# A change to a kernel

A Trainium2 kernel in raw Bass. Each change is traced through the code before it is run; then its result is given, and at the end why.

## The inputs

From the reference program:

~~~python
D_MODEL = 1024
BATCH = 1
SEQ = 256
DEPTH = 1
DEC_BATCH = 8
DEC_SEQ = 4
PAST_LEN = 256
PAGE_SIZE = 128
HEAD_DIM = 64
DSA_GROUPS = ((128, 1), (512, 4), (2048, 16))
DSA_HEADS = 4
DSA_BLOCK = 128
MOBA_HEADS = 4
MOBA_BLOCK = 256
MOBA_TOPK = 3
MOBA_Q_CHUNK = 64
ROT_DIM = HEAD_DIM // 4
ROPE_THETA = 500000.0
D_FF = -(-8 * D_MODEL // (3 * 256)) * 256
N_DSA_GROUPS = len(DSA_GROUPS)
DSA_WIDTH = N_DSA_GROUPS * DSA_HEADS * HEAD_DIM
DSA_OUT = DSA_HEADS * HEAD_DIM
MOBA_WIDTH = MOBA_HEADS * HEAD_DIM
W_IN_SPLITS = [DSA_WIDTH, 2 * DSA_WIDTH, 3 * DSA_WIDTH, 3 * DSA_WIDTH + MOBA_WIDTH,
               3 * DSA_WIDTH + 2 * MOBA_WIDTH, 3 * DSA_WIDTH + 3 * MOBA_WIDTH,
               3 * DSA_WIDTH + 3 * MOBA_WIDTH + D_MODEL]
W_IN_COLS = 3 * DSA_WIDTH + 3 * MOBA_WIDTH + 2 * D_MODEL
LN_EPS = 1e-5
ALPHA = (2 * DEPTH) ** 0.25
BETA = (8 * DEPTH) ** -0.25
kernel_name = "dilated_moba_gated_deepnorm_decoder_step"
_drawn_inputs = setup_inputs
def setup_inputs(seed: int = 0) -> dict:
    key = jax.random.key(seed)
    ks = jax.random.split(key, 24)
    f32 = jnp.float32
    nrm = lambda k, shape, s: jax.random.normal(k, shape, f32) * s
    n_pages = PAST_LEN // PAGE_SIZE
    n_used = DEC_BATCH * n_pages
    n_phys = n_used + max(1, n_used // 4)
    page_table = jax.random.permutation(ks[0], n_phys)[:n_used].reshape(DEC_BATCH, n_pages).astype(jnp.int32)
    lw = [min(w, PAST_LEN) for w, _ in DSA_GROUPS]
    return {
        'x_prompt': nrm(ks[1], (BATCH, SEQ, D_MODEL), 1.0),
        'x_sample': nrm(ks[2], (DEC_BATCH, DEC_SEQ, D_MODEL), 1.0),
        'cache_kv_a0': nrm(ks[3], (DEPTH, DEC_BATCH, lw[0], 2, DSA_HEADS, HEAD_DIM), 1.0),
        'cache_kv_a1': nrm(ks[4], (DEPTH, DEC_BATCH, lw[1], 2, DSA_HEADS, HEAD_DIM), 1.0),
        'cache_kv_a2': nrm(ks[5], (DEPTH, DEC_BATCH, lw[2], 2, DSA_HEADS, HEAD_DIM), 1.0),
        'cache_kv_b': nrm(ks[6], (DEPTH, n_phys, PAGE_SIZE, 2, MOBA_HEADS, HEAD_DIM), 1.0),
        'page_table': page_table,
        'c_prompt': nrm(ks[7], (BATCH, D_MODEL), 1.0),
        'c_sample': nrm(ks[8], (DEC_BATCH, D_MODEL), 1.0),
        'w_ada': nrm(ks[9], (DEPTH, D_MODEL, 6 * D_MODEL), 0.5 * D_MODEL ** -0.5),
        'b_ada': nrm(ks[10], (DEPTH, 6 * D_MODEL), 0.02),
        'w_in': nrm(ks[11], (DEPTH, D_MODEL, W_IN_COLS), D_MODEL ** -0.5),
        'w_pa': nrm(ks[12], (DEPTH, DSA_OUT, D_MODEL), DSA_OUT ** -0.5),
        'w_pb': nrm(ks[13], (DEPTH, MOBA_WIDTH, D_MODEL), MOBA_WIDTH ** -0.5),
        'w_o': nrm(ks[14], (DEPTH, D_MODEL, D_MODEL), BETA * D_MODEL ** -0.5),
        'ln1_g': 1.0 + nrm(ks[15], (DEPTH, D_MODEL), 0.02),
        'ln1_b': nrm(ks[16], (DEPTH, D_MODEL), 0.02),
        'w_up': nrm(ks[17], (DEPTH, D_MODEL, 2 * D_FF), D_MODEL ** -0.5),
        'w_down': nrm(ks[18], (DEPTH, D_FF, D_MODEL), BETA * D_FF ** -0.5),
        'ln2_g': 1.0 + nrm(ks[19], (DEPTH, D_MODEL), 0.02),
        'ln2_b': nrm(ks[20], (DEPTH, D_MODEL), 0.02),
    }
def setup_inputs(seed=0):
    import zlib
    import numpy as np
    out = dict(_drawn_inputs(seed))
    spreads = {}
    factors = {'cache_kv_b': 6.395, 'ln1_g': 7.707, 'ln1_b': 7.771, 'ln2_g': 8.014, 'ln2_b': 8.339}
    for name, (base, spread) in spreads.items():
        noise = np.random.default_rng([zlib.crc32(name.encode()), seed]).standard_normal(out[name].shape)
        drawn = base * np.exp(spread * noise) if base else spread * noise
        out[name] = __import__('jax').numpy.asarray(drawn.astype(out[name].dtype))
    for name, factor in factors.items():
        out[name] = (out[name] * factor).astype(out[name].dtype)
    return out
~~~

## The kernel

This version passes the check below. Parts that the changes do not touch are left out, as marked.

~~~python
import math
from contextlib import ExitStack
import concourse.bass as bass
from concourse import mybir
from concourse.alu_op_type import AluOpType as ALU
F32 = mybir.dt.float32
F32R = mybir.dt.float32r
ACT = mybir.ActivationFunctionType
D = 1024
KT = D // 128
PROMPT = 256
DEC_B, DEC_T = 8, 4
# ... lines 13 to 17 left out
E = 64
ROT = E // 4
# ... lines 20 to 27 left out
SCALE = E ** -0.5
# ... lines 29 to 45 left out
def ropetables():
# ... lines 47 to 52 left out
    for base in (0, E):
# ... lines 54 to 89 left out
C_MS = C_SIN + TOK
# ... lines 91 to 127 left out
KV_LOADS = 3 + N_PAGES
KV_PLACES = 8
K_PLACE = [(0, 0), (1, 0), (2, 0), (3, 0), (7, 0), (0, 1), (1, 1), (2, 1)]
N_POOL_STORES = 8
def block_at(t, blk):
    if isinstance(blk, int):
        return t[:, blk, :]
    return t[:, bass.ds(blk, 1), :].rearrange("p a t -> p (a t)")
ADA_BANK = (6, 7, 6, 7, 6, 7, 6, 7, 6, 7, 2, 7)
ADA_BUF = (0, 1, 2, 3, 4, 0, 1, 2, 3, 4, 2, 3, 4, 2, 3, 4, 2, 4, 2, 4, 3, 2)
N_ADA_LATE = 2
MIX_ADA = [range(N_ADA0 + (4 * m + 2) // 3, N_ADA0 + (4 * m + 6) // 3) for m in range(9)]
def ada_chunk(n):
    if ADA2 <= n < ADA2 + 2:
        return 22 + n - ADA2
    return None
def n_halves(n):
    if ada_chunk(n) is not None:
        return 0
    return 1 if n >= DOWN0 and (n - DOWN0) % 6 == 5 else 2
FIRST_HALF = [sum(n_halves(m) for m in range(n)) for n in range(DOWN0 + 13)]
N_ADA_BEFORE = [sum(ada_chunk(m) is not None for m in range(n)) for n in range(DOWN0 + 13)]
H_MIX, H_GATE, H_PAB, H_WO, H_UP, H_DOWN, H_END = (FIRST_HALF[n] for n in (MIX0, GATE0, PAB0, WO0, UP_FIRST, DOWN0, DOWN0 + 12))
ROPED = (0, 1, 2, 3, 4, 5, 9, 10)
class Count:
    def __init__(self, sem):
        self.sem, self.n = sem, 0
    def up(self, ins):
        ins.then_inc(self.sem, 1)
        self.n = self.n + 1
def q_blk(g, hp):
    return 2 * g + hp if g < 3 else 18 + hp
def k_blk(g, hp):
    return 6 + 2 * g + hp if g < 3 else 20 + hp
def v_blk(g, hp):
    return 12 + 2 * g + hp if g < 3 else 22 + hp
def gate_slot(g):
    return ([22, 23, 30, 31, 24, 25, 26, 27, 28, 29, 12, 13, 14, 15, 16, 17])[g]
GATES_EARLY = 3
UNITS = [(0, t, (h,)) for t in (1, 0) for h in range(4)] + [(1, t, (h, h + 1)) for t in (1, 0) for h in (0, 2)]
N_UNITS = len(UNITS)
def rows_before(u):
    return sum(len(heads) for _, _, heads in UNITS[:u])
def keys_of(u):
    br, t, _ = UNITS[u]
    return (3 if br == 0 else 1) * 128 * (t + 1)
def cols_of(u):
    return keys_of(u) * len(UNITS[u][2])
def scores_of(s):
    if 2 <= s < 10:
        return (s - 2, s - 1) if s % 2 == 0 else ()
    return (s - 2,) if 10 <= s < N_UNITS + 2 else ()
def scored_by(u):
    return u // 2 + 1 if u < 8 else u - 3
def groups_of(u):
    br, t, _ = UNITS[u]
    return (3,) if br else (2, 0, 1) if t and u % 2 else (0, 1, 2)
def score_col(u, i):
    br, t, _ = UNITS[u]
    return (768 if t else 512) * (u % 2) if br == 0 else 512 * i
def mask_col(u):
    br, t, _ = UNITS[u]
    if br == 0:
        return (C_MA1 + (0 if u % 2 else 256)) if t else C_MA0
    return C_MB1 if t else C_MB1 + 128
def turn_banks(u):
    return (5, 7) if u < 4 else (4, 5)
def build(nc, x_prompt, x_sample, cache_a, cache_rows, cache_b, page_table, c_prompt, c_sample, w_ada, b_ada, w_in,
          w_pa, w_pb, w_o, ln1_g, ln1_b, w_up, w_down, ln2_g, ln2_b, const,
          y_prompt, y_sample, kv_prompt, kv_sample):
    ctx = ExitStack()
    base = nc.sbuf_base if isinstance(nc.sbuf_base, int) else 0
    at = [(base + 63) // 64 * 64]
    def sb(name, shape, dt=F32, offset=None):
        size = 4
        for n in shape[1:]:
            size *= n
        if offset is None:
            offset = at[0]
            at[0] += (size + 31) // 32 * 32
        return nc.alloc_sbuf_tensor_at(name, list(shape), dt, offset=offset), offset
    xT, _ = sb("xT", [128, KT, TOK])
    act_hi, _ = sb("act_hi", [128, KT, TOK], F32R)
    act_lo, _ = sb("act_lo", [128, KT, TOK], F32R)
    raw, _ = sb("raw", [128, RAW, 2048])
    w_hi, _ = sb("w_hi", [128, SPLIT, 1024], F32R)
    w_lo, _ = sb("w_lo", [128, SPLIT, 1024], F32R)
    cst, _ = sb("cst", [128, C_END])
    qkvg, o_qkvg = sb("qkvg", [128, 32, TOK])
    kvin, o_kvin = sb("kvin", [128, 2, 6, 256])
    kT, o_kT = sb("kT", [128, 1664])
    qz, o_qz = sb("qz", [128, 4, 2, 4, 48])
    tok, o_tok = sb("tok", [128, 3, 2, 1024])
    tmp, o_tmp = sb("tmp", [128, 3840])
    o_tokens, o_otok = sb("o_tokens", [128, 2, 2, 256])
    q_rows, _ = sb("q_rows", [128, 4, 2, 128], F32, o_otok)
    mod, _ = sb("mod", [128, 48, 9])
    rowbuf, o_rowbuf = sb("rowbuf", [128, 2, 512])
    mod_t, _ = sb("mod_t", [128, 8, 9])
    c_z, _ = sb("c_z", [128, KT, 32])
    small, _ = sb("small", [128, 128])
    rows, _ = sb("rows", [64, 128], F32, o_tmp + 12288)
    pages, _ = sb("pages", [1, DEC_B * N_PAGES], mybir.dt.int32)
    x_tok, _ = sb("x_tok", [128, 3, D], F32, o_tok)
    s_msk, _ = sb("s_msk", [128, 832], F32, o_tmp)
    s_prb, _ = sb("s_prb", [128, 832], F32, o_tmp + 832 * 4)
    s_prbT, _ = sb("s_prbT", [128, 10, 128], F32, o_qz)
    kc_a, _ = sb("kc_a", [128, 2, 704], F32, o_kT)
    kc_b, _ = sb("kc_b", [128, 2, 704], F32, o_tmp)
    newk, _ = sb("newk", [128, 2, 4, SAMPLE], F32, o_kT + 2 * 704 * 4)
    assert 2 * 704 + 2 * 4 * SAMPLE <= 1664
    msk, _ = sb("msk", [128, 768], F32, o_tmp)
    prb, _ = sb("prb", [128, 2, 768], F32, o_tmp + 768 * 4)
    prbT, _ = sb("prbT", [128, 2, 768], F32, o_tmp + 3 * 768 * 4)
    oT_hi, _ = sb("oT_hi", [128, 4, TOK], F32R, o_kT)
    oT_lo, _ = sb("oT_lo", [128, 4, TOK], F32R, o_qz)
    assert 4 * TOK <= 2 * 832 and 4 * TOK <= 4 * 2 * 4 * 48
    f_hi, _ = sb("f_hi", [128, FT, TOK], F32R, o_qkvg)
    f_lo, _ = sb("f_lo", [128, FT, TOK], F32R, o_qkvg + FT * TOK * 4)
    assert o_qkvg + 2 * FT * TOK * 4 <= o_tok
    gain_rows, _ = sb("gain_rows", [96, D], F32R, o_tok)
    diag, _ = sb("diag", [128, KT, 128], F32, o_tok + 4 * D)
    stat_cols, _ = sb("stat_cols", [128, 3, 32], F32R, o_tok + 5 * 4 * D)
    stat_rows, _ = sb("stat_rows", [96, 128], F32R, o_tok + 5 * 4 * D + 512)
    gain_raw, _ = sb("gain_raw", [96, D], F32, o_tok + 2 * 4 * D)
    gain_hi, _ = sb("gain_hi", [96, D], F32R, o_tok + 3 * 4 * D)
    gain_lo, _ = sb("gain_lo", [96, D], F32R, o_tok + 4 * 4 * D)
    gain_cols, _ = sb("gain_cols", [128, KT])
    y_tok, _ = sb("y_tok", [128, 3, D], F32, o_tok + 2 * D * 4)
    silu_t, _ = sb("silu_t", [128, 2, TOK], F32, o_tmp)
    f_t, _ = sb("f_t", [128, 2, TOK], F32, o_tmp + 2 * TOK * 4)
    rstd, _ = sb("rstd", [128, TOK], F32, o_tmp + 4 * TOK * 4)
    h_t, _ = sb("h_t", [128, 2, TOK], F32, o_tmp + 5 * TOK * 4)
    k_early, _ = sb("k_early", [128, 6, 256], F32, o_qkvg + 24 * TOK * 4)
# ... lines 262 to 281 left out
    psum = nc.alloc_psum_tensor("psum", [128, 8, 512], F32)
# ... lines 283 to 291 left out
    acc_free = [sem("acc_free0"), sem("acc_free1")]
# ... lines 293 to 307 left out
    scored, maxed, exped, turned, prbT_a, prbT_b, pv_done, o_ready = (sem(n) for n in (
        "scored", "maxed", "exped", "turned", "prbT_a", "prbT_b", "pv_done", "o_ready"))
# ... lines 310 to 604 left out
    def unit_mm(pe, nb, slot, bank, rhs_ready=None, before=0):
# ... lines 606 to 654 left out
    def _(pe):
# ... lines 656 to 707 left out
        for m in range(9):
            for q in MIX_ADA[m]:
                ada_start(pe, q)
            for hh in range(2):
                nb = H_MIX + 2 * m + hh
                pe.wait_ge(acc_free[hh], m + 1)
# ... lines 714 to 716 left out
        for j in range(8):
# ... lines 718 to 720 left out
            if j == 1:
                pe.wait_ge(acc_free[0], 10)
                pe.wait_ge(acc_free[1], 10)
            for kind in range(2):
                bank = 2 * (1 - j % 2) + kind
                if kind == 0:
                    if g == 3:
                        pe.wait_ge(acc_free[hp], 10)
                    elif g == 0:
                        pe.wait_ge(acc_free[hp], 1)
# ... lines 731 to 776 left out
        def gate(g):
            pe.wait_ge(acc_free[g % 2], 10 + g // 2)
# ... lines 779 to 786 left out
        def sample_probs_turn():
            pe.wait_ge(prob_s, 2)
            for n, (c0, nc_) in enumerate(S_PIECES):
                mm = nc.tensor.transpose(psum[0:nc_, 5 + n // 4, 128 * (n % 4):128 * (n % 4) + 128],
                                         s_prb[:, c0:c0 + nc_], ident)
                if n in (3, 7, 9):
                    mm.then_inc(probT_turned, 1)
        def sample_new():
            pe.wait_ge(masked_s, 1)
            for g in range(4):
                mm = nc.tensor.matmul(psum[:, 7, 256 * (g // 3):256 * (g // 3) + 256], s_prbT[0:SAMPLE, 6 + g, :],
                                      tok[0:SAMPLE, 2, 1, 256 * g:256 * g + 256], start=(g == 0), stop=(g >= 2),
                                      skip_group_check=True)
            mm.then_inc(pv_s, 1)
        def sample_values(half):
            if half == 1:
                pe.wait_ge(masked_s, 2)
            for q in range(4):
                place, before = kv_place(4 * half + q, 1)
                pe.wait_ge(kv_in[place], 16 * KV_LOADS * (before + 1))
            for n, (tile, nr, br) in enumerate(((0, 128, 0), (1, 128, 0), (2, 128, 0), (5, 64, 0), (3, 128, 1), (4, 128, 1))):
                for q in range(4):
                    mm = nc.tensor.matmul(psum[32 * q:32 * q + 32, 7, 256 * br:256 * br + 256],
                                          s_prbT[0:nr, n, 32 * q:32 * q + 32], kv_tiles(4 * half + q, 1, tile)[0:nr, 0, :],
                                          start=(n == 0), stop=(n in (3, 5)), skip_group_check=True)
            mm.then_inc(pv_s, 1)
        def score(u, i, n):
            br, t, heads = UNITS[u]
            h, nk = heads[i], 128 * (t + 1)
            g, p0, c0 = groups_of(u)[n], E * (h % 2), score_col(u, i) + nk * n
            return nc.tensor.matmul(psum[:, 2 + c0 // 512, c0 % 512:c0 % 512 + nk],
                                    qkvg[p0:p0 + E, q_blk(g, h // 2), 128 * t:128 * t + 128],
                                    qkvg[p0:p0 + E, k_blk(g, h // 2), 0:nk], start=True, stop=True, skip_group_check=True)
        def prompt_scores(us):
            if us[0] >= 1:
                pe.wait_ge(maxed, rows_before(us[0]))
            u = us[0]
            if u < 4:
                score(u, 0, 2).then_inc(half_bank, 1)
                score(u + 1, 0, 1)
                score(u, 0, 0)
                pe.wait_ge(half_bank, u // 2 + 1)
                score(u + 1, 0, 0)
                score(u, 0, 1)
                mm = score(u + 1, 0, 2)
            elif u < 8:
                for n in range(3):
                    score(u, 0, n)
                    mm = score(u + 1, 0, n)
            else:
                for i in range(2):
                    mm = score(u, i, 0)
            mm.then_inc(scored, 1)
        def prompt_turn(u):
            pe.wait_ge(exped, rows_before(u + 1))
            if u == 0:
                pe.wait_ge(probT_s, 2)
            else:
                pe.wait_ge(prbT_a, u)
                pe.wait_ge(prbT_b, min(u, 4))
            for n in range(cols_of(u) // 128):
                mm = nc.tensor.transpose(psum[:, turn_banks(u)[n // 4], 128 * (n % 4):128 * (n % 4) + 128],
                                         prb[:, u % 2, 128 * n:128 * n + 128], ident)
            mm.then_inc(turned, 1)
        def prompt_values(u):
# ... lines 852 to 864 stand in the diff
                        n += 1
            mm.then_inc(pv_done, 1)
        def outputs_turn(br):
            for f in range(2):
                for t in range(2):
                    mm = nc.tensor.transpose(psum[:, 3 - br, 256 * f + 128 * t:256 * f + 128 * t + 128],
                                             o_tokens[:, t, br, 128 * f:128 * f + 128], ident)
            mm.then_inc(oT_turned, 1)
        for s in range(1, 16):
            if s + 2 < 16:
                gate(s + 2)
            if s == 2:
                pe.wait_ge(max_s, 2)
                prompt_scores(scores_of(s))
                sample_probs_turn()
            elif scores_of(s):
                prompt_scores(scores_of(s))
            if 3 <= s < N_UNITS + 3:
                prompt_turn(s - 3)
            if 4 <= s < N_UNITS + 4:
                prompt_values(s - 4)
            if s in (8, 13):
                sample_values(s // 13)
            if s == 11:
                sample_new()
            if s == 14:
                pe.wait_ge(o_ready, 8)
                pe.wait_ge(maxed, 16)
                outputs_turn(0)
        pe.wait_ge(own_added, 1)
        for f in range(4):
# ... lines 896 to 903 stand in the diff
            if h == 0:
                pe.wait_ge(oT_l, 2)
            if h == 1:
                pe.wait_ge(oT_l, 3)
            wh, wl = w_hi[:, nb % SPLIT, :], w_lo[:, nb % SPLIT, :]
            for m in range(4):
                n = 4 * h + m
                if n < 2:
                    pe.wait_ge(acc_free[n], 18)
                if n >= 4:
                    pe.wait_ge(gated_ready, n - 3)
                for k in range(2):
                    c = 512 * k + 128 * m
# ... lines 917 to 922 stand in the diff
            m = SUM_ORDER[n]
            pe.wait_ge(squared, n + 1)
            ones_mm(3, xT, m, False, n == KT - 1)
            mm = ones_mm(6, qkvg[:, 8:16, :], m, False, n == KT - 1)
            if n == KT - 1:
                mm.then_inc(sums_done, 1)
        def quarter_sums(first, last):
            pe.wait_ge(squared, last)
            for bank, src in ((4, xT), (5, qkvg[:, 8:16, :])):
                for q in range(last - first):
                    mm = nc.tensor.matmul(psum[32 * q:32 * q + 32, bank, 0:TOK], cst[:, C_W32:C_W32 + 32], src[:, SUM_ORDER[first + q], :],
                                          start=(first == 0), stop=(first > 0), skip_group_check=True)
            mm.then_inc(quarters_done, 1)
        def gather_quarters():
            pe.wait_ge(quarters_x, 1)
            ones_mm(3, part_sum, 0, True, False)
            pe.wait_ge(quarters_sq, 1)
            ones_mm(6, part_sum, 1, True, False)
        def wo_part(m, k):
            slot = (H_WO + m) % SPLIT
            wh, wl = part(w_hi, slot, False), part(w_lo, slot, False)
            mm = mm3(psum[:, WO_BANK[m], 0:TOK], wh[:, k, :], wl[:, k, :], act_hi[:, k, :], act_lo[:, k, :], k == 0, k == KT - 1)
            if k == KT - 1:
                mm.then_inc(half_used, 1)
        for m in range(2):
            pe.wait_ge(lo_ready, H_WO + m + 1)
            for k in range(4):
                pe.wait_ge(merged_lo, k + 1)
                wo_part(m, k)
        for k in range(4, KT):
            pe.wait_ge(merged_lo, k + 1)
            for m in range(2):
                wo_part(m, k)
        for m in range(2, KT):
            if m >= 4:
                pe.wait_ge(z_ready, m - 1)
            unit_mm(pe, H_WO + m, (H_WO + m) % SPLIT, WO_BANK[m])
            if m == SHIFT_BLOCKS:
                for k in range(SHIFT_BLOCKS):
                    pe.wait_ge(z_ready, k + 1)
                    mm = ones_mm(2, xT, k, k == 0, k == SHIFT_BLOCKS - 1)
                mm.then_inc(shift_done, 1)
            if m == 6:
                quarter_sums(0, 4)
                quarter_sums(4, IN_QUARTERS)
        gather_quarters()
        sums(6)
        sums(7)
        ada_start(pe, 20)
        ada_start(pe, 21)
        ada_ring(pe, ADA2)
        ada_ring(pe, ADA2 + 1)
        ada_turn(pe, 10)
        ada_turn(pe, 11)
        def first_up_pair():
            pe.wait_ge(z_ready, KT)
            pe.wait_ge(lo_ready, H_UP + 3)
            for k in range(KT):
                pe.wait_ge(h2_lo, H2_LO_AT[k])
                for q in range(3):
                    wh, wl = (part(w, (H_UP + q) % SPLIT, False) for w in (w_hi, w_lo))
                    mm = mm3(psum[:, UP_BANK[q], 0:TOK], wh[:, k, :], wl[:, k, :], act_hi[:, k, :], act_lo[:, k, :], k == 0, k == KT - 1)
                    if k == KT - 1:
                        mm.then_inc(half_used, 1)
            unit_mm(pe, H_UP + 3, (H_UP + 3) % SPLIT, UP_BANK[3])
# ... lines 988 to 1074 left out
    def _(act):
# ... lines 1076 to 1099 left out
        for q in (0, 2, 4):
            act.wait_ge(first_done, q + 1)
            nc.scalar.activation(qkvg[:, FIRST_BLK + q, :], psum[:, q, 0:TOK], ACT.Copy).then_inc(acc_free[0] if q == 0 else v_free, 1)
# ... lines 1103 to 1108 left out
                    ada_rows(ROWS_AT[m])
                if c in ROPED:
                    act.wait_ge(half_used, nb + 1)
                    nc.scalar.activation(qkvg[:, 2 * c + hh, :], psum[:, hh, 0:TOK], ACT.Copy).then_inc(evicted, 1)
                if nb + AHEAD < H_GATE + 2:
                    hi_static(act, nb + AHEAD)
        for j in range(8):
            act.wait_ge(tok_turned, 2 * j + 1)
            bank = 2 * (1 - j % 2)
            nc.scalar.activation(tok[:, 0:2, 1, 128 * j:128 * j + 128],
                                 psum[:, bank, 0:256].rearrange("p (t c) -> p t c", t=2), ACT.Copy)
            nc.scalar.activation(tok[0:SAMPLE, 2, 1, 128 * j:128 * j + 128], psum[0:SAMPLE, bank, 256:384],
                                 ACT.Copy).then_inc(v_tok, 1)
        def gate_copy(g):
            act.wait_ge(half_used, H_GATE + g + 1)
            if g == 0:
                act.wait_ge(tok_turned, 16)
            nc.scalar.activation(qkvg[:, gate_slot(g), :], psum[:, g % 2, 0:TOK], ACT.Copy).then_inc(acc_free[g % 2], 1)
        for i in range(16):
            act.wait_ge(kt_turned, i + 1)
            if i >= 4:
                act.wait_ge(scored_s, i // 4)
            nc.scalar.activation(keys_at(i % 4)[:, 0:384], psum[:, 4 + 2 * (i % 2), 0:384], ACT.Copy).then_inc(kt_x, 1)
            if i in (5, 7):
                hi_static(act, H_GATE + i // 2)
            if i in (5, 9, 13):
                gate_copy(i // 4 - 1)
            if i in (11, 13):
                hi_static(act, H_GATE + (i - 3) // 2)
        for br, (c0, c1) in enumerate(((0, 544), (544, 832))):
            act.wait_ge(max_s, br + 1)
            nc.scalar.activation(s_prb[:, c0:c1], s_msk[:, c0:c1], ACT.Exp, bias=small[:, 4 + br:5 + br], scale=SCALE,
                                 accum_out=small[:, 6 + br:7 + br]).then_inc(exp_s, 1)
        def softmax_exp(u):
            if u >= 2:
                act.wait_ge(turned, u - 1)
            if u == 0:
                act.wait_ge(probT_turned, 3)
            for i in range(len(UNITS[u][2])):
                r, n = rows_before(u) + i, keys_of(u)
                act.wait_ge(maxed, r + 1)
                nc.scalar.activation(prb[:, u % 2, i * n:i * n + n], msk[:, i * n:i * n + n], ACT.Exp,
                                     bias=small[:, 16 + r:17 + r], scale=SCALE, accum_out=small[:, 32 + r:33 + r]).then_inc(exped, 1)
        def prbT_copy(u):
            act.wait_ge(turned, u + 1)
            if u >= 2:
                act.wait_ge(pv_done, u - 1)
            n = min(512, cols_of(u))
            nc.scalar.activation(prbT[:, u % 2, 0:n], psum[:, turn_banks(u)[0], 0:n], ACT.Copy).then_inc(prbT_a, 1)
        def sigmoids(c0, c1):
            nc.scalar.activation(qkvg[:, c0:c1, :], qkvg[:, c0:c1, :], ACT.Sigmoid).then_inc(gate_ready, 1)
        hi_static(act, H_GATE + 6)
        for s in range(1, 16):
            if s + 2 < 16:
                gate_copy(s + 2)
                hi_static(act, H_GATE + s + 2 + AHEAD)
            if s == 2:
                for n0, n1, rows_n, turned_n in ((0, 3, 128, 1), (3, 4, 64, 1), (4, 6, 128, 2), (6, 8, SAMPLE, 2), (8, 10, SAMPLE, 3)):
                    act.wait_ge(probT_turned, turned_n)
                    c0 = 128 * (n0 % 4)
                    src = psum[0:rows_n, 5 + n0 // 4, c0:c0 + 128 * (n1 - n0)].rearrange("p (k c) -> p k c", c=128)
                    ins = nc.scalar.activation(s_prbT[0:rows_n, n0:n1, :], src, ACT.Copy)
                    if n1 in (8, 10):
                        ins.then_inc(probT_s, 1)
            if 2 <= s < N_UNITS + 2:
# ... lines 1174 to 1182 stand in the diff
                                 ACT.Copy).then_inc(oT_h, 1)
        oT_leading(0)
# ... lines 1185 to 1192 stand in the diff
        for h in range(4):
            hi_static(act, H_PAB + h + AHEAD)
            if h % 2 == 1:
                for m in range(2 * h - 2, 2 * h + 2):
                    act.wait_ge(merged, m + 1)
                    nc.scalar.activation(act_hi[:, m, :], qkvg[:, m, :], ACT.Copy).then_inc(merged_hi, 1)
        def square(m, ready, value):
            act.wait_ge(ready, value)
            nc.scalar.activation(qkvg[:, 8 + m, :], xT[:, m, :], ACT.Square).then_inc(squared, 1)
        for m in range(KT):
            if m < AHEAD:
                hi_static(act, H_WO + m + AHEAD)
            if m == SHIFT_BLOCKS:
                act.wait_ge(shift_done, 1)
                nc.scalar.activation(shift[:], psum[:, 2, 0:TOK], ACT.Copy, scale=float(KT // SHIFT_BLOCKS)).then_inc(shift_ready, 1)
            if m == 4:
                square(4, z_ready, 5)
                square(0, shifted, 5)
            if m == 5:
                square(1, shifted, 6)
                square(2, shifted, 7)
                square(3, shifted, 8)
                square(5, z_ready, 6)
            if m == 7:
                act.wait_ge(quarters_done, 2)
                nc.scalar.activation(part_sum[:, 0, :], psum[:, 4, 0:TOK], ACT.Copy).then_inc(quarters_x, 1)
                hi_static(act, H_UP + 3)
            if m >= 6:
                square(m, z_ready, m + 1)
            if 4 <= m < 7:
                hi_static(act, H_UP + m - 4)
        nc.scalar.activation(small[:, 70:71], cst[:, C_EPS:C_EPS + 1], ACT.Sqrt)
        act.wait_ge(sums_done, 1)
        nc.scalar.activation(off_sq[:], psum[:, 3, 0:TOK], ACT.Square).then_inc(off_ready, 1)
        nc.scalar.activation(off_mean[:], psum[:, 3, 0:TOK], ACT.Copy).then_inc(off_ready, 1)
        act.wait_ge(var_ready, 1)
        nc.scalar.activation(rstd[:], off_sq[:], ACT.Sqrt, bias=cst[:, C_EPS:C_EPS + 1]).then_inc(std_ready, 1)
        ada_rows(10)
        ada_rows(11)
        def h2_leading(m):
            act.wait_ge(h2_ready, m + 1)
            nc.scalar.activation(act_hi[:, m, 0:PROMPT], h2_t[:, m, 0:PROMPT], ACT.Identity,
                                 bias=mod[:, 24 + m, 0:1]).then_inc(h2_hi, 1)
        def h2_sample_leading(part_n, k0, k1):
            act.wait_ge(h2s_ready, part_n)
            nc.scalar.activation(act_hi[:, k0:k1, PROMPT:TOK], h2_t[:, k0:k1, PROMPT:TOK], ACT.Copy).then_inc(h2_hi, 1)
        h2_leading(0)
        h2_sample_leading(1, 0, 2)
        h2_leading(1)
        h2_leading(2)
        h2_sample_leading(2, 2, KT)
        for m in range(3, KT):
            h2_leading(m)
        def up_pair(j, k, i):
            for q in range(4):
                nb = j * 4 + (H_UP + q)
                if q < 2:
                    act.wait_ge(half_used, nb + 1)
                    if not isinstance(j, int) or j >= 1:
                        act.wait_ge(f_ready, j * 2 + (q - 1))
                    nc.scalar.activation(silu_t[:, q, :], psum[:, q, 0:TOK], ACT.Silu).then_inc(silu_ready, 1)
                if isinstance(j, int):
                    hi_static(act, nb + AHEAD)
                else:
# ... lines 1257 to 1294 left out
    def _(dve):
        V = nc.vector
        def link(ins):
            dve_link.up(ins)
# ... lines 1299 to 1362 left out
        for q in (1, 3, 5):
# ... lines 1364 to 1367 left out
            V.tensor_copy(qkvg[:, FIRST_BLK + q, :], psum[:, q, 0:TOK]).then_inc(acc_free[1] if q == 1 else v_free, 1)
        lo_static(dve, 10)
        lo_static(dve, 11)
        def rope_first(ru, hh, turn):
            dve.wait_ge(evicted, ru + 1)
            V.stream_shuffle(rope_t[:, hh, :], psum[:, hh, 0:TOK], SWAP).then_inc(acc_free[hh], 1)
            dve.wait_ge(acc_free[hh], turn + 1)
# ... lines 1375 to 1379 left out
        def queries_by_row(g):
            for hp in range(2):
                for h2 in range(2):
                    dst = qz[E * h2:E * h2 + E, g, hp, :, :].rearrange("p q (s c) -> p q s c", c=16)
                    dst = dst[:, :, 0:3:2, 8 * hp + 4 * h2:8 * hp + 4 * h2 + 4]
                    src = qkvg[E * h2:E * h2 + E, q_blk(g, hp), PROMPT:TOK].rearrange("p (s q t) -> p q s t", s=2, t=4)
                    ins = V.tensor_copy(dst, src)
            ins.then_inc(qz_ready, 1)
        dve.wait_ge(tables_in, 16)
        for m, c in enumerate(MIX_C):
            ru = 2 * ROPED.index(c) if c in ROPED else None
            for hh in range(2):
# ... lines 1392 to 1394 left out
                else:
                    dve.wait_ge(half_used, nb + 1)
                    V.tensor_copy(qkvg[:, 2 * c + hh, :], psum[:, hh, 0:TOK]).then_inc(acc_free[hh], 1)
# ... lines 1398 to 1402 left out
            if ROWS_AT.get(m) is not None:
                ada_add(ROWS_AT[m])
            if ru is not None:
                dve.wait_ge(roped, ru + 2)
            if m == 4:
                dve.wait_ge(qz_zero, 1)
            if m in (4, 5, 6):
                queries_by_row(m - 4)
            if m == 7:
                queries_by_row(3)
        for j in range(8):
            dve.wait_ge(tok_turned, 2 * j + 2)
            bank = 3 - 2 * (j % 2)
            V.tensor_copy(tok[:, 0:2, 0, 128 * j:128 * j + 128], psum[:, bank, 0:256].rearrange("p (t c) -> p t c", t=2))
            V.tensor_copy(tok[0:SAMPLE, 2, 0, 128 * j:128 * j + 128], psum[0:SAMPLE, bank, 256:384]).then_inc(k_tok, 1)
        dve.wait_ge(masks_in, 16)
        for i in range(16):
            dve.wait_ge(kt_turned, i + 1)
            if i >= 4:
                dve.wait_ge(scored_s, i // 4)
            V.tensor_copy(keys_at(i % 4)[:, 384:704], psum[:, 5 + 2 * (i % 2), 0:320]).then_inc(kt_y, 1)
            if i in (5, 7):
                lo_static(dve, H_GATE + i // 2)
            if i in (11, 13):
                lo_static(dve, H_GATE + (i - 3) // 2)
            if i == 9:
                dve.wait_ge(ada_mod, 10)
                gain, bias = (lnp[:, c:c + 8].unsqueeze(2).broadcast_to([128, 8, 9]) for c in (48, 56))
                link(V.tensor_tensor(mod_t[:, :, :], mod[:, 32:40, :], bias, ALU.mult))
                link(V.tensor_tensor(mod[:, 24:32, :], mod[:, 24:32, :], mod_t[:, :, :], ALU.add))
                link(V.tensor_tensor(mod[:, 32:40, :], mod[:, 32:40, :], gain, ALU.mult))
        dve.wait_ge(scored_s, 4)
        for j, (c0, c1, bank, o0) in enumerate(((0, 448, 2, 0), (448, 544, 3, 0), (544, 832, 3, 96))):
            ins = V.tensor_tensor_reduce(s_msk[:, c0:c1], psum[:, bank, o0:o0 + c1 - c0], cst[:, C_MS + c0:C_MS + c1],
                                         1.0, -3.0e38, ALU.add, ALU.max, small[:, j:j + 1])
            link(ins)
        link(V.tensor_tensor(small[:, 1:2], small[:, 0:1], small[:, 1:2], ALU.max))
        V.tensor_scalar(small[:, 4:5], small[:, 1:2], -SCALE, None, ALU.mult).then_inc(max_s, 1)
        V.tensor_scalar(small[:, 5:6], small[:, 2:3], -SCALE, None, ALU.mult).then_inc(max_s, 1)
        def softmax_max(u):
            br, t, heads = UNITS[u]
            dve.wait_ge(scored, scored_by(u))
            if u == 0:
                dve.wait_ge(probT_turned, 3)
            else:
                dve.wait_ge(exped, rows_before(u))
            n, m0 = keys_of(u), mask_col(u)
            for i in range(len(heads)):
                r = rows_before(u) + i
                src = psum[:, 2:5, :].rearrange("p b c -> p (b c)")[:, score_col(u, i):score_col(u, i) + n]
                link(V.tensor_tensor_reduce(msk[:, i * n:i * n + n], src, cst[:, m0:m0 + n], 1.0, -3.0e38, ALU.add, ALU.max,
                                            small[:, 112 + r:113 + r]))
                V.tensor_scalar(small[:, 16 + r:17 + r], small[:, 112 + r:113 + r], -SCALE, None, ALU.mult).then_inc(maxed, 1)
        def prbT_copy(u):
            n = cols_of(u)
            if n > 512:
                dve.wait_ge(turned, u + 1)
                if u >= 2:
                    dve.wait_ge(pv_done, u - 1)
                V.tensor_copy(prbT[:, u % 2, 512:n], psum[:, turn_banks(u)[1], 0:n - 512]).then_inc(prbT_b, 1)
        def out_copy(u):
            br, t, heads = UNITS[u]
            r0, r1 = rows_before(u), rows_before(u + 1)
            dve.wait_ge(exped, r1)
# ... lines 1467 to 1473 stand in the diff
            dve.wait_ge(pv_s, part + 1)
            if part == 0:
                dve.wait_ge(scored, scored_by(7))
            c = C_SELM + (0, 8, 4)[part]
            pick = cst[:, c:c + 4].unsqueeze(2).broadcast_to([128, 4, E])
            dst = min(part, 1)
            for br in range(2):
                ins = V.tensor_tensor(o_masked[:, dst, 256 * br:256 * br + 256].rearrange("p (j e) -> p j e", e=E),
                                      psum[:, 7, 256 * br:256 * br + 256].rearrange("p (j e) -> p j e", e=E), pick, ALU.mult)
            ins.then_inc(masked_s, 1)
            if part > 0:
                dve.wait_ge(masked_s, part + 1)
                ins = V.tensor_tensor(o_masked[:, 0, :], o_masked[:, 0, :], o_masked[:, 1, :], ALU.add)
                if part == 2:
                    ins.then_inc(own_added, 1)
                else:
                    link(ins)
        def oT_rest(br):
            dve.wait_ge(oT_h, 1 if br == 0 else 3)
            V.tensor_tensor(oT_lo[:, 2 * br:2 * br + 2, 0:PROMPT], psum[:, 3 - br, :].rearrange("p (k c) -> p k c", c=PROMPT),
                            oT_hi[:, 2 * br:2 * br + 2, 0:PROMPT].bitcast(F32), ALU.subtract).then_inc(oT_l, 1)
        for s in range(1, 16):
            if s == 1:
                dve.wait_ge(exp_s, 2)
                link(V.reciprocal(small[:, 10:12], small[:, 6:8]))
                for br, (c0, c1) in enumerate(((0, 544), (544, 832))):
                    V.tensor_scalar(s_prb[:, c0:c1], s_prb[:, c0:c1], small[:, 10 + br:11 + br], None, ALU.mult).then_inc(prob_s, 1)
                lo_static(dve, H_GATE + 6)
            if s + 2 < 16:
                lo_static(dve, H_GATE + s + 2 + AHEAD)
            if 2 <= s < N_UNITS + 2:
                softmax_max(s - 2)
            if 3 <= s < N_UNITS + 3:
# ... lines 1507 to 1522 stand in the diff
            V.tensor_tensor(act_lo[:, m, :], qkvg[:, m, :], act_hi[:, m, :].bitcast(F32), ALU.subtract).then_inc(merged_lo, 1)
        for h in range(4):
            dve.wait_ge(gate_ready, (2, 3, 4, 5)[h])
            for m in range(4):
                blk = 4 * (h // 2) + m
                if m < 3:
                    dve.wait_ge(pab_done, 3 * h + m + 1)
                else:
                    dve.wait_ge(half_used, H_PAB + h + 1)
                if h == 3:
                    dve.wait_ge(merged, m + 1)
                gate = qkvg[:, gate_slot(blk + 8 * (h % 2)), :]
                dst = gated[:, m, :] if h % 2 else qkvg[:, blk, :]
                V.tensor_tensor(dst, psum[:, PAB_BANK[m], 0:TOK], gate, ALU.mult).then_inc(gated_ready, 1)
            if h < 2:
                lo_static(dve, H_PAB + h + AHEAD)
            if h == 2:
                for m in range(4):
                    merged_rest(m)
        lo_static(dve, H_PAB + 2 + AHEAD)
        lo_static(dve, H_PAB + 3 + AHEAD)
        for m in range(4, KT):
            merged_rest(m)
        def residual(m, bank, gi, done):
            g3 = mod[:, 8 * gi + m, 1:9].unsqueeze(2).broadcast_to([128, DEC_B, DEC_T])
            t3 = h_t[:, m % 2, 0:SAMPLE].rearrange("p (b t) -> p b t", t=DEC_T)
            p3 = psum[:, bank, PROMPT:TOK].rearrange("p (b t) -> p b t", t=DEC_T)
            link(V.tensor_tensor(t3, p3, g3, ALU.mult))
            link(V.tensor_tensor(xT[:, m, PROMPT:TOK], xT[:, m, PROMPT:TOK], h_t[:, m % 2, 0:SAMPLE], ALU.add))
            V.scalar_tensor_tensor(xT[:, m, 0:PROMPT], psum[:, bank, 0:PROMPT], mod[:, 8 * gi + m, 0:1], xT[:, m, 0:PROMPT],
                                   ALU.mult, ALU.add).then_inc(done, 1)
        dve.wait_ge(x_scaled, 1)
        for m in range(KT):
            if m < KT - 1:
                dve.wait_ge(half_used, H_WO + m + 1)
            if m >= 4:
                dve.wait_ge(shifted, m - 3)
            if m == KT - 1:
                dve.wait_ge(quarters_done, 2)
                V.tensor_copy(part_sum[:, 1, :], psum[:, 5, 0:TOK]).then_inc(quarters_sq, 1)
                dve.wait_ge(half_used, H_WO + m + 1)
            residual(m, WO_BANK[m], 2, z_ready)
            lo_static(dve, H_WO + m + AHEAD)
        dve.wait_ge(off_ready, 1)
        V.tensor_tensor(off_sq[:], psum[:, 6, 0:TOK], off_sq[:], ALU.subtract).then_inc(var_ready, 1)
        def centre_pair(m):
            x2 = xT[:, m:m + 2, 0:PROMPT]
            dve_link.up(V.tensor_tensor(x2, x2, off_mean[:, 0:PROMPT].unsqueeze(1).broadcast_to([128, 2, PROMPT]), ALU.subtract))
        dve.wait_ge(off_ready, 2)
        centre_pair(0)
        dve.wait_ge(std_ready, 1)
        V.reciprocal(rstd[:], rstd[:]).then_inc(rstd_ready, 1)
        dve.wait_ge(rstd_ready, 1)
        dve.wait_ge(dve_link.sem, dve_link.n)
        def h2_scaled(m):
            V.scalar_tensor_tensor(h2_t[:, m, 0:PROMPT], xT[:, m, 0:PROMPT], mod[:, 32 + m, 0:1], rstd[:, 0:PROMPT],
                                   ALU.mult, ALU.mult).then_inc(h2_ready, 1)
        def h2_sample_rest(nth, k0, k1):
            dve.wait_ge(h2_hi, nth)
            V.tensor_tensor(act_lo[:, k0:k1, PROMPT:TOK], h2_t[:, k0:k1, PROMPT:TOK], act_hi[:, k0:k1, PROMPT:TOK].bitcast(F32),
                            ALU.subtract).then_inc(h2_lo, 1)
        def h2_rest(m):
            dve.wait_ge(h2_hi, H2_HI_AT[m])
            V.scalar_tensor_tensor(act_lo[:, m, 0:PROMPT], h2_t[:, m, 0:PROMPT], mod[:, 24 + m, 0:1], act_hi[:, m, 0:PROMPT].bitcast(F32),
# ... lines 1587 to 1688 left out
    def _(pool):
# ... lines 1690 to 1705 left out
        for h2 in range(2):
            pool.wait_ge(new_keys, 8 * h2 + 8)
            for g in range(4):
                for hp in range(2):
                    dst = q_rows[E * h2:E * h2 + E, g, hp, :].rearrange("p (q s c) -> p q s c", s=2, c=16)
                    src = qkvg[E * h2:E * h2 + E, q_blk(g, hp), PROMPT:TOK].rearrange("p (s q t) -> p q s t", s=2, t=4)
# ... lines 1712 to 1733 left out
        def step(ins):
            steps.up(ins)
# ... lines 1736 to 1782 left out
_OUTS = [(1, PROMPT, D), (DEC_B, DEC_T, D)] + \
        [(1, 1, min(w, PROMPT), 2, 4, E) for w in WIN] + [(1, 1, PROMPT, 2, 4, E)] + \
        [(1, DEC_B, b, 2, 4, E) for b in BUF] + [(1, DEC_B, DEC_T, 2, 4, E)]
# ... lines 1786 to 1810 left out
~~~

## The check

Each version is built for the chip and then run in the instruction-level simulator with its race detector on. The run must end, and the outputs must be finite and agree with the reference within bounds. A version can fail by a data race, a semaphore race, a deadlock, NaN or inf, wrong values, a read of memory that it has not written, or a refusal by the build. The simulator fills memory that was never written with NaN and refuses most reads of bytes that still belong to an earlier tile.

## Change 1, to the kernel above

~~~diff
--- before.py
+++ after.py
@@ -852,13 +852,14 @@
             br, t, heads = UNITS[u]
             pe.wait_ge(prbT_a, u + 1)
             pe.wait_ge(prbT_b, min(u + 1, 4))
-            if u >= 1:
-                pe.wait_ge(o_ready, u)
+            if u >= 2:
+                pe.wait_ge(o_ready, u - 1)
             groups, n = groups_of(u), 0
             for i, h in enumerate(heads):
                 for g in groups:
                     for kb in range(t + 1):
-                        mm = nc.tensor.matmul(psum[:, 6, E * i:E * i + E], prbT[:, u % 2, 128 * n:128 * n + 128],
+                        c = 128 * (u % 2) + E * i
+                        mm = nc.tensor.matmul(psum[:, 6, c:c + E], prbT[:, u % 2, 128 * n:128 * n + 128],
                                               tok[:, kb, 1, 256 * g + E * h:256 * g + E * h + E],
                                               start=(g == groups[0] and kb == 0), stop=(g == groups[-1] and kb == t),
                                               skip_group_check=True)
@@ -896,8 +897,6 @@
             mm = nc.tensor.matmul(psum[:, 7, SAMPLE * f:SAMPLE * f + SAMPLE], o_masked[:, 0, 128 * f:128 * f + 128],
                                   cst[:, C_SEL:C_SEL + SAMPLE], start=(f == 0), stop=True, skip_group_check=True)
         mm.then_inc(sel_done, 1)
-        pe.wait_ge(o_ready, N_UNITS)
-        outputs_turn(1)
         for h in range(4):
             nb = H_PAB + h
             pe.wait_ge(lo_ready, nb + 1)
@@ -917,6 +916,9 @@
                     mm = mm3(psum[:, PAB_BANK[m], 0:TOK], wh[:, c:c + 128], wl[:, c:c + 128],
                              oT_hi[:, 2 * (h % 2) + k, :], oT_lo[:, 2 * (h % 2) + k, :], k == 0, k == 1)
                 mm.then_inc(half_used if m == 3 else pab_done, 1)
+                if n == 1:
+                    pe.wait_ge(o_ready, N_UNITS)
+                    outputs_turn(1)
         def ones_mm(bank, src, m, first, last):
             return nc.tensor.matmul(psum[:, bank, 0:TOK], ones, src[:, m, :], start=first, stop=last)
         def sums(n):
@@ -1174,9 +1176,6 @@
                 softmax_exp(s - 2)
             if 3 <= s < N_UNITS + 3:
                 prbT_copy(s - 3)
-        act.wait_ge(acc_free[0], 18)
-        act.wait_ge(acc_free[1], 18)
-        sigmoids(22, 24)
         def oT_leading(br):
             act.wait_ge(oT_turned, br + 1)
             nc.scalar.activation(oT_hi[:, 2 * br:2 * br + 2, 0:PROMPT], psum[:, 3 - br, :].rearrange("p (k c) -> p k c", c=PROMPT),
@@ -1185,8 +1184,11 @@
         act.wait_ge(sel_done, 1)
         nc.scalar.activation(oT_hi[:, :, PROMPT:TOK], psum[:, 7, 0:4 * SAMPLE].rearrange("p (k c) -> p k c", c=SAMPLE),
                              ACT.Copy).then_inc(oT_h, 1)
+        act.wait_ge(acc_free[0], 18)
+        act.wait_ge(acc_free[1], 18)
+        sigmoids(22, 24)
+        oT_leading(1)
         sigmoids(28, 32)
-        oT_leading(1)
         sigmoids(12, 14)
         sigmoids(24, 28)
         sigmoids(14, 18)
@@ -1467,7 +1469,8 @@
             link(V.reciprocal(small[:, 96 + r0:96 + r1], small[:, 32 + r0:32 + r1]))
             dve.wait_ge(pv_done, u + 1)
             for i, h in enumerate(heads):
-                ins = V.tensor_scalar(o_tokens[:, t, br, E * h:E * h + E], psum[:, 6, E * i:E * i + E],
+                c = 128 * (u % 2) + E * i
+                ins = V.tensor_scalar(o_tokens[:, t, br, E * h:E * h + E], psum[:, 6, c:c + E],
                                       small[:, 96 + r0 + i:97 + r0 + i], None, ALU.mult)
             ins.then_inc(o_ready, 1)
         def own_rows(part):
@@ -1507,16 +1510,18 @@
                 prbT_copy(s - 3)
             if s == 14:
                 own_rows(2)
-            if s >= 4:
+            if 4 <= s < 14:
                 out_copy(s - 4)
             if s == 9:
                 own_rows(0)
             if s == 12:
                 own_rows(1)
         oT_rest(0)
+        out_copy(N_UNITS - 2)
         dve.wait_ge(oT_h, 2)
         V.tensor_tensor(oT_lo[:, :, PROMPT:TOK], psum[:, 7, 0:4 * SAMPLE].rearrange("p (k c) -> p k c", c=SAMPLE),
                         oT_hi[:, :, PROMPT:TOK].bitcast(F32), ALU.subtract).then_inc(oT_l, 1)
+        out_copy(N_UNITS - 1)
         oT_rest(1)
         def merged_rest(m):
             dve.wait_ge(merged_hi, m + 1)
~~~

### Trace

1. The diff, hunk by hunk.
 - PE `prompt_values`: the wait `o_ready >= u` from u=1 becomes `o_ready >= u - 1` from u=2; the output moves to columns `c = 128 * (u % 2) + E * i` of PSUM bank 6.
 - PE tail: `pe.wait_ge(o_ready, N_UNITS)` and `outputs_turn(1)` (bank 2, semaphore `oT_turned`) leave the place before the `h` loop.
 - PE `h` loop: the same two lines return after `n == 1`.
 - ACT tail: two `acc_free` waits and `sigmoids(22, 24)` move behind the sample `oT_h` copy; `oT_leading(1)` moves ahead of `sigmoids(28, 32)`.
 - DVE `out_copy`: reads bank 6 at the new `c`.
 - DVE loop: `out_copy` runs for s=4..13 only; units 10 and 11 are copied around the `oT_lo` work.

2. Columns. With E=64, a unit has one head (u<8) or two (u=8..11). Even units use 0..63 or 0..127, and odd units 128..191 or 128..255. Writer and reader compute the same `c`. The highest column is 255 of 512, so everything stays inside bank 6. The output is F32 and DVE may read PSUM, so the operands remain legal.

3. Does a later `start` damage an earlier partial sum? The Trainium skill's PSUM page says `first_mm` clears the written-bits of the whole bank on the quadrants written, but not the data. Unit u starts after all matmuls of unit u-1 were issued, and TensorE matmuls complete in program order. Unit u-1 has no accumulation left to do. Within a two-head unit, head 1 starts after head 0 has ended. Accumulated values are therefore safe.

4. Is a column half reused before it is read? Unit 2 writes columns 0..63, last used by unit 0, and waits `o_ready >= 1`, which out_copy(0) raises. Unit 6 waits for 5, so out_copy(4) is done. Unit 11 waits for 10, so out_copy(9) is done. No byte is overwritten early.

5. Can PE write unit u in bank 6 while DVE still reads unit u-1 there? Take u=5. PE reaches prompt_values(5) at s=9 with `prbT_a >= 6`, `prbT_b >= min(6,4) = 4` and `o_ready >= 4`. That last value proves only out_copy(0..3). DVE runs out_copy(4) at its s=8 after `dve.wait_ge(pv_done, 5)`, reading `psum[:, 6, 0:64]`. PE raised pv_done to 5 at the end of prompt_values(4), one trip before writing `psum[:, 6, 128:192]`. The old wait `o_ready >= 5` separated the two; the new one does not.

6. Does another wait on PE's path supply that order? Before prompt_values(5) in trip s=9 stand gate(11), an empty scores_of(9), and prompt_turn(6). prompt_turn(6) waits `exped >= rows_before(7) = 7`, then `prbT_a >= 6` and `prbT_b >= 4`. The seventh exp is unit 6's and needs `maxed >= 7`, raised by softmax_max(6) at DVE s=8. In that trip softmax_max stands before prbT_copy and out_copy, so `maxed >= 7` says nothing about out_copy(4). `prbT_a` comes from ACT, whose printed waits are on PE events and `maxed`. `prbT_b` has already reached 4 from units 0..3.

7. An even trip may differ: u=2, s=6. PE runs prompt_scores((4, 5)) and waits `maxed >= rows_before(4) = 4`, raised by softmax_max(3) at DVE s=5. prompt_turn(3) waits `exped >= 4`, which follows that same maxed. prompt_values(2) waits `prbT_b >= 3`, raised by prbT_copy(2) at DVE s=5. out_copy(1) is the last line of that trip, after both. The new `o_ready >= 1` is met by out_copy(0). So out_copy(1), reading columns 128..191 of bank 6, has no order with prompt_values(2), writing columns 0..63. Part of gate() is left out. The printed lo_static for its weights is issued AHEAD gates earlier, so no ordering by that route shows.

8. The first pair is weaker still. For u=1 the new code has no o_ready wait at all. PE at s=5 needs `prbT_a >= 2` and `prbT_b >= 2`. The latter comes from prbT_copy(1) at DVE s=4, before out_copy(0) in the same trip. PE may therefore start unit 1 at columns 128..191 just when DVE starts out_copy(0) at columns 0..63.

9. Do disjoint columns make this harmless? The PSUM page of the Trainium skill says a TensorE write and a VectorE read of one bank and quadrant at the same time collide even at disjoint columns, and its rule is to guard by bank and quadrant. Both accesses cover all 128 partitions, so all four quadrants are shared. Columns 0..255 of 512 F32 lie in one 2 KiB bank, so the double buffer does not reach a second bank.

10. Does the surrounding code treat banks as the unit of conflict? In prompt_scores, `score(u, 0, 2)` ends at column 767 of the score space (bank 3, first half), while `score(u + 1, 0, 0)` starts at 768 (bank 3, second half). The heads differ in p0, 0 against 64, so the row tiles differ. PE waits on `half_bank` between these two byte-disjoint writes. ACT and DVE evacuations likewise take separate banks, such as `turn_banks(u)[0]` and `[1]`.

11. Could the tail deadlock? prompt_values(11) at s=15 needs `o_ready >= 10`, which DVE reaches at s=13. Its s=14 work, own_rows(2), needs pv_s 3 from PE s=13. oT_rest(0) needs `oT_h >= 1`, from oT_turned 1 at PE s=14. out_copy(10) needs pv_done 11, also PE s=14. ACT's `oT_h` 2 needs sel_done, which follows own_added. out_copy(11) then follows pv_done 12. PE's h=0 needs `oT_l >= 2`, and n==1 needs `o_ready >= 12`. Neither depends on oT_leading(1). No cycle appears.

12. Semaphore numbering in the tail. `oT_h` still counts oT_leading(0), sample, oT_leading(1), matching DVE's waits 1, 2, 3. `oT_l` counts oT_rest(0), sample, oT_rest(1), so h=0 at 2 has branch 0 and sample columns, and h=1 at 3 has branch 1. `gate_ready` keeps its sigmoid order. `gated_ready` for h=0 waits for two sigmoids; ACT meets oT_leading(1) first, which needs oT_turned 2 from PE after n==1. PE's first gated wait is at n=4, so this holds.

13. Bank 2 for the moved outputs_turn(1): the values of PAB_BANK are left out. The old order already placed this transpose ahead of every h=0 matmul, with only `oT_l >= 3` at h=1 behind it. Moving it behind n=0 and n=1 adds a clash only if one of those two uses bank 2. Their waits on acc_free[0] and acc_free[1] point to banks 0 and 1, but this cannot be settled from the printed lines.

14. Weighing. Byte overlap, accumulation bits, counts and the tail's wait cycle close. What stays open is bank 6: from u=1 on, PE writes one half while out_copy(u-1) may read the other, with no wait between them. It is met first at units 0 and 1. Whether a given run overlaps the pair depends on timing, but the order is missing for every u. The forecast is a PSUM bank conflict between the TensorE write and the VectorE read.

Verdict before the run: it fails with a data race (chance of passing: 18 in 100).

### Result

The version failed with a data race.

~~~text
PsumBankConflict: PSUM bank conflict (core 0): PE WRITE(psum) and the earlier DVE READ(psum) both use PSUM bank 6, partitions 0-31, and nothing orders them: the earlier instruction is DVE instruction #217 and engine PE is only synchronized with DVE instructions through #215.
Prior Instruction I-5865 : DVE TensorScalarPtr wait:S[pv_done]>=1 out=[dt.float32@o_tokens_62_set+512:[[1024, 128], [1, 64]]] in=[dt.float32@psum_set+3072:[[4096, 128], [1, 64]], dt.float32@small_68_set+96:[[128, 128], [1, 1]]] op0=AluOpType.mult reverse0=False op1=AluOpType.bypass reverse1=False apply_transpose=False is_tensor_scalar_addr=False is_scalar_tensor_tensor=False is_tensor_tensor_scan=False negate_second_output=False  update:S[o_ready]++1
Current Instruction I-2154 :  PE Matmult wait:S[prbT_b]>=2 out=[dt.float32@psum_set+3200:[[4096, 128], [1, 64]]] in=[dt.float32@tok_60_set+1600:[[6144, 128], [1, 64]], dt.float32@prbT_80_set+768:[[1536, 128], [1, 128]]] start_tensor_calc=True stop_tensor_calc=False tile_size=(128, 128) tile_position=(0, 0) 
~~~

## Why change 1 failed

Another version passed the same check. Against the failing version:

~~~diff
--- before.py
+++ after.py
@@ -192,6 +192,8 @@
     return C_MB1 if t else C_MB1 + 128
 def turn_banks(u):
     return (5, 7) if u < 4 else (4, 5)
+def values_bank(u):
+    return 5 if u >= 5 and u % 2 else 6
 def build(nc, x_prompt, x_sample, cache_a, cache_rows, cache_b, page_table, c_prompt, c_sample, w_ada, b_ada, w_in,
           w_pa, w_pb, w_o, ln1_g, ln1_b, w_up, w_down, ln2_g, ln2_b, const,
           y_prompt, y_sample, kv_prompt, kv_sample):
@@ -852,14 +854,13 @@
             br, t, heads = UNITS[u]
             pe.wait_ge(prbT_a, u + 1)
             pe.wait_ge(prbT_b, min(u + 1, 4))
-            if u >= 2:
-                pe.wait_ge(o_ready, u - 1)
+            if u >= 1:
+                pe.wait_ge(o_ready, u if u < 6 else u - 1)
             groups, n = groups_of(u), 0
             for i, h in enumerate(heads):
                 for g in groups:
                     for kb in range(t + 1):
-                        c = 128 * (u % 2) + E * i
-                        mm = nc.tensor.matmul(psum[:, 6, c:c + E], prbT[:, u % 2, 128 * n:128 * n + 128],
+                        mm = nc.tensor.matmul(psum[:, values_bank(u), E * i:E * i + E], prbT[:, u % 2, 128 * n:128 * n + 128],
                                               tok[:, kb, 1, 256 * g + E * h:256 * g + E * h + E],
                                               start=(g == groups[0] and kb == 0), stop=(g == groups[-1] and kb == t),
                                               skip_group_check=True)
@@ -1469,8 +1470,7 @@
             link(V.reciprocal(small[:, 96 + r0:96 + r1], small[:, 32 + r0:32 + r1]))
             dve.wait_ge(pv_done, u + 1)
             for i, h in enumerate(heads):
-                c = 128 * (u % 2) + E * i
-                ins = V.tensor_scalar(o_tokens[:, t, br, E * h:E * h + E], psum[:, 6, c:c + E],
+                ins = V.tensor_scalar(o_tokens[:, t, br, E * h:E * h + E], psum[:, values_bank(u), E * i:E * i + E],
                                       small[:, 96 + r0 + i:97 + r0 + i], None, ALU.mult)
             ins.then_inc(o_ready, 1)
         def own_rows(part):
~~~

The change weakened the PE wait before `prompt_values(u)` from `o_ready >= u` to `u - 1` from u=2 and dropped it for u=1. It separated the outputs only by columns, `c = 128 * (u % 2) + E * i`, all in bank 6.

The message names units 0 and 1. The read at `psum+3072` (6·512) with `small+96` is `out_copy(0)`. The write at `psum+3200` (column 128), from `prbT+768`, is the first matmul of `prompt_values(1)`. Its last DVE wait, `prbT_b>=2`, is met by `prbT_copy(1)`, which DVE issues before the reciprocal and multiply of `out_copy(0)`. That fits PE being synchronized through #215 while the read is #217.

The deciding rule, in the message and the Trainium skill's PSUM page, is that engines must be ordered per bank and quadrant, disjoint columns included. The original `o_ready >= u` gave that order.

The repair restores `u` for u<6. From u=5, `values_bank` puts odd units in bank 5 and even ones in bank 6, so `u - 1` then covers the last reader of the same bank. Bank 5's transposes end with unit 3, since later units need at most 512 columns; `prbT_a` covers their copy. This cures the fault. A chip would be harmed when the accesses overlap: the page reports `PSUM_COLLISION` and wrong read data.

The trace in hindsight. Step 8 found the exact pair, units 0 and 1, and step 9 supplied the bank rule that decides it. The result confirms that `prbT_b >= 2` leaves `out_copy(0)` unordered; the later pairs traced in steps 5 to 7 were not run to a report. Step 7 leans on the left-out part of `gate()` and on `AHEAD`. Step 13 guesses banks 0 and 1 from the `acc_free` waits, because `PAB_BANK` is not printed. The passing version keeps the moved `outputs_turn(1)` and the tail copies, so the simulator raised no objection to the tail doubts of steps 11 to 13; on a chip they are not run.

To carry over. When a wait between a TensorE writer and a VectorE reader is relaxed because the output is double-buffered, check that the two buffers lie in different PSUM banks or quadrants, not merely in different columns. Then check that the relaxed count still covers the last reader of the bank being written.
